# A change to a kernel

A Trainium2 kernel in raw Bass. Each change is traced through the code before it is run; then its result is given, and at the end why.

## The inputs

From the reference program:

~~~python
D_MODEL = 1024
BATCH = 1
SEQ = 256
DEPTH = 2
N_A_LAYERS = DEPTH // 2
N_B_LAYERS = DEPTH - N_A_LAYERS
NSA_HEADS = 16
NSA_HEAD_DIM = D_MODEL // NSA_HEADS
NSA_KV_GROUPS = 2
NSA_HEADS_PER_GROUP = NSA_HEADS // NSA_KV_GROUPS
NSA_KV_WIDTH = NSA_KV_GROUPS * NSA_HEAD_DIM
NSA_GATE_WIDTH = 3 * NSA_HEADS
NSA_IN_WIDTH = D_MODEL + 6 * NSA_KV_WIDTH + NSA_GATE_WIDTH
CMP_BLOCK = 32
CMP_STRIDE = 16
CMP_MLP_HIDDEN = 128
SLC_BLOCK = 64
SLC_TOPK = 16
WINDOW = 512
NSA_Q_BLOCK = 64
FORCE_BONUS = 1000.0
DIFF_HEADS = 8
DIFF_HEAD_DIM = D_MODEL // (2 * DIFF_HEADS)
DIFF_V_DIM = 2 * DIFF_HEAD_DIM
DIFF_Q_BLOCK = 128
ROPE_THETA = 500000.0
ROPE_FRACTION = 4
D_FF = 2816
DEEPNORM_ALPHA = (2 * DEPTH) ** 0.25
DEEPNORM_BETA = (8 * DEPTH) ** -0.25
NORM_EPS = 1e-5
NEG = -1e30
kernel_name = 'yoco_nsa_diffattn_macaron_deepnorm'
~~~

The reference program's inputs, by name, type and shape:

~~~text
x: float32 [1, 256, 1024]
ffn1_w_gate: float32 [2, 1024, 2816]
ffn1_w_up: float32 [2, 1024, 2816]
ffn1_w_down: float32 [2, 2816, 1024]
ffn2_w_gate: float32 [2, 1024, 2816]
ffn2_w_up: float32 [2, 1024, 2816]
ffn2_w_down: float32 [2, 2816, 1024]
ln_g: float32 [2, 3, 1024]
ln_b: float32 [2, 3, 1024]
a_w_in: float32 [1, 1024, 1840]
a_cmp_pos_k: float32 [1, 32, 64]
a_cmp_w1_k: float32 [1, 2048, 128]
a_cmp_b1_k: float32 [1, 128]
a_cmp_w2_k: float32 [1, 128, 64]
a_cmp_pos_v: float32 [1, 32, 64]
a_cmp_w1_v: float32 [1, 2048, 128]
a_cmp_b1_v: float32 [1, 128]
a_cmp_w2_v: float32 [1, 128, 64]
a_w_out: float32 [1, 1024, 1024]
b_w_kv_shared: float32 [1024, 2048]
b_w_q: float32 [1, 1024, 1024]
b_lambda_q1: float32 [1, 64]
b_lambda_k1: float32 [1, 64]
b_lambda_q2: float32 [1, 64]
b_lambda_k2: float32 [1, 64]
b_subln_g: float32 [1, 128]
b_w_out: float32 [1, 1024, 1024]
~~~

## The kernel

This version passes the check below. Parts that the changes do not touch are left out, as marked.

~~~python
from contextlib import ExitStack
import concourse.bass as bass
from concourse import mybir
F32 = mybir.dt.float32
F32R = mybir.dt.float32r
BF16 = mybir.dt.bfloat16
ALU = mybir.AluOpType
ACT = mybir.ActivationFunctionType
AX = mybir.AxisListType
P = 128
SEQ, D, FF, DEPTH = 256, 1024, 2816, 2
TOKS = SEQ // P
KT = D // P
FT = FF // P
NSA_HEADS, NSA_GROUPS, DH = 16, 2, 64
CMP_BLOCK, CMP_STRIDE, HID = 32, 16, 128
# ... lines 17 to 19 left out
ROT = DH // 4
KV_COLS = 6 * NSA_GROUPS * DH + 3 * NSA_HEADS
# ... lines 22 to 44 left out
    for tok in range(TOKS):
# ... lines 46 to 55 left out
DIFF_NORM_STEP = {0: 6, 1: 8, 2: 12}
OUT_HIGH_STEPS = {8: (0,), 9: (1, 2), 10: (3,), 11: (4, 5), 12: (6,), 13: (7,)}
OUT_LOW_STEPS = {9: (0,), 10: (1, 2), 11: (3,), 12: (4, 5), 13: (6,), 14: (7,)}
# ... lines 59 to 65 stand in the diff
             6: ((("qr", 1, 2),), (("qr", 1, 3),))}
DIFF_QUERY_STEPS = {0: (4, 5), 1: (6,), 2: (7,)}
def job_steps(jobs):
# ... lines 69 to 78 left out
def count_events():
    unit, fill, turn = {}, {}, []
# ... lines 81 to 85 left out
    for stage in STAGES:
        groups = ("first", "down") if stage.startswith("ffn") else range(2) if stage in ("nsa_in", "kv") else range(1)
        for g in groups:
            for tok in range(TOKS):
                fill[stage, g, tok] = e
# ... lines 91 to 106 stand in the diff
                if tr:
                    turn.append(("p", "nsa", i - 2))
                if i in PCT_STEPS:
                    turn.append(("pc", PCT_STEPS.index(i)))
                for part in LATE_PARTS["nsa"].get(i, ()):
                    turn.append(("qr", "nsa", 1, part))
                if i in TILE0_DONE["nsa"]:
                    turn.append(("x", "nsa_o", 0, TILE0_DONE["nsa"].index(i)))
            pair("x", "nsa_o", 1)
        if stage == "diff_q":
            turn.extend([(name, "diff", tok, part) for name, tok, part in DIFF_EARLY])
            for i, _, tr, pv in job_steps(DIFF_JOBS):
                first, second = DIFF_LATE.get(i, ((), ()))
                turn.extend([(name, "diff", tok, part) for name, tok, part in first])
                if tr:
                    turn.append(("p", "diff", i - 2))
                turn.extend([(name, "diff", tok, part) for name, tok, part in second])
                if i in TILE0_DONE["diff"]:
                    turn.append(("x", "diff_o", 0, TILE0_DONE["diff"].index(i)))
            pair("x", "diff_o", 1)
        if stage in NORM_OF and stage != "ffn3":
# ... lines 128 to 134 stand in the diff
        in_stage = 4 if g == "first" else UNITS_FFN
    else:
# ... lines 137 to 151 left out
def build_program(nc, x_in, x_turned, const, squares_in, w_gate_up, w_downs, ln_g, ln_b, w_in, w_out_a,
                  cmp_pos, cmp_w1, cmp_b1, cmp_w2, w_kv, w_q, lambdas, subln_g, w_out_b, out):
    with ExitStack() as ctx:
        def sb(name, shape, dt=F32, scope=ctx):
            return scope.enter_context(nc.sbuf_tensor(name, shape, dt))
        def sem(name):
            return ctx.enter_context(nc.semaphore(name))
# ... lines 159 to 164 left out
        xt_hi, xt_lo = xt[:, 0], xt[:, 1]
# ... lines 166 to 169 left out
        id_r = sb("id_r", [P, P + DH], F32R)
# ... lines 171 to 174 left out
        w2_sb = sb("w2_sb", [P, 2, DH])
        w2k2 = sb("w2k2", [P, 2, DH])
        lam_in = sb("lam_in", [P, 4, DH])
# ... lines 178 to 191 left out
        with late:
            k_nat = sb("k_nat", [P, TOKS, D], scope=late)
# ... lines 194 to 202 left out
        nsa = ExitStack()
        with nsa:
            kv_a = sb("kv_a", [P, TOKS, KV_COLS], scope=nsa)
            nq = sb("nq", [P, TOKS, D], scope=nsa)
            nqs = sb("nqs", [P, NSA_HEADS, SEQ], F32R, nsa)
            nks = sb("nks", [P, 2, 2, NSA_GROUPS, SEQ], F32R, nsa)
            blk = sb("blk", [P, 2, CMP_BLOCK // 2, NSA_GROUPS * N_CMP], scope=nsa)
            w1v = sb("w1v", [P, CMP_BLOCK // 2, HID], scope=nsa)
# ... lines 211 to 213 left out
            vcb = sb("vcb", [P, NSA_GROUPS, 8, DH], scope=nsa)
# ... lines 215 to 219 left out
        lam_pr = y[:, 0, 0:2 * DH].rearrange("p (a d) -> p a d", d=DH)
# ... lines 221 to 223 left out
        dq = k_nat
        nqt = y[:].rearrange("p t (k s) -> p (t k) s", s=SEQ)
# ... lines 226 to 239 stand in the diff
        acc = ctx.enter_context(nc.psum_tensor("acc", [P, 4, 512], F32))
        trb = ctx.enter_context(nc.psum_tensor("trb", [P, 2, 512], F32))
        aux = ctx.enter_context(nc.psum_tensor("aux", [P, 2, 512], F32))
        half_gate, half_up = [aux[:]], [acc[:, 0:2]]
        full_gate, full_up = [trb[:], acc[:, 0:2]], [aux[:], acc[:, 2:4]]
# ... lines 245 to 276 left out
        tr_full = sem("tr_full")
        tr_hi = sem("tr_hi")
        tr_free = [sem(f"tr_free{bank}") for bank in range(2)]
        beside_hi = sem("beside_hi")
        beside_ready = sem("beside_ready")
# ... lines 282 to 288 left out
        rope_done = sem("rope_done")
# ... lines 290 to 292 left out
        cmp_ready = sem("cmp_ready")
# ... lines 294 to 316 left out
        swap = id_r[:, DH:DH + P]
# ... lines 318 to 334 left out
        def _(sp):
# ... lines 336 to 343 left out
            def load_ffn(stage):
# ... lines 345 to 355 left out
                def first_group():
                    def turned(part):
# ... lines 358 to 407 left out
        def _(pool):
# ... lines 409 to 419 left out
            def load_norm(k):
                if k:
                    pool.wait_ge(x_ready, 2 * k)
                if k in (1, 4):
                    kind, jobs = ("nsa", NSA_JOBS) if k == 1 else ("diff", DIFF_JOBS)
                    pool.wait_ge(tr_full, TURN_OF["p", kind, len(jobs) - 1] + 1)
# ... lines 426 to 443 left out
            def split_unit(n, quarters=range(4)):
# ... lines 445 to 447 left out
                for q in quarters:
                    part = slice(q * k * c // 4, (q + 1) * k * c // 4)
                    hi = w_hi[:, slot, part]
# ... lines 451 to 467 left out
            pool.dma_start(w1v[:], cmp_w1[1].rearrange("(l p) h -> p l h", p=P)).then_inc(w1_in, 16)
            for tok in range(TOKS):
# ... lines 470 to 472 left out
                ins.then_inc(rope_done, 1)
                pool.wait_ge(rope_done, tok + 1)
            for tok in range(TOKS):
                pool.wait_ge(acc_free, FILL_OF["nsa_in", 1, tok] + 1)
                pool.wait_ge(tr_full, TURN_OF["q", tok, 1] + 1)
                if tok:
                    pool.wait_ge(rope_done, 3)
                rotate(heads_of(nq, tok, 0, 16), tok, 16).then_inc(rope_done, 1)
# ... lines 481 to 485 left out
            for tok in range(TOKS):
                pool.wait_ge(acc_free, FILL_OF["kv", 0, tok] + 1)
                if tok:
                    pool.wait_ge(rope_done, 5)
                rotate(heads_of(k_nat, tok, 0, 16), tok, 16).then_inc(rope_done, 1)
            load_norm(3)
            inverse_root(3)
            def rotate_queries(tok, half):
# ... lines 494 to 497 left out
                pool.wait_ge(rope_done, 6 + 2 * tok + half)
                rotate(heads_of(dq, tok, half * 512, 8), tok, 8).then_inc(rope_done, 1)
            def swap_keys(tok):
                for half in range(2):
                    for part in (2 * half, 2 * half + 1):
                        t = TURN_OF["kr", "diff", tok, part]
                        pool.wait_ge(tr_free[t % 2], t // 2 + 1)
                    at = slice(8 * half, 8 * half + 8), slice(tok * P, (tok + 1) * P)
                    for to, of in ((0, DH), (DH, 0)):
                        pool.dma_start(dks[to:to + DH, 1, at[0], at[1]], dks[of:of + DH, 0, at[0], at[1]]).then_inc(
# ... lines 508 to 525 left out
        def _(act):
            def split_unit(n, slot, in_count, used):
# ... lines 528 to 531 left out
                act.activation(w_hi[:, slot, 0:k * c], raw[:, slot, 0:k * c], ACT.Copy).then_inc(hi_ready, 1)
# ... lines 533 to 535 left out
            def high_part(name, dst):
                act.wait_ge(tr_full, TURN_OF[name] + 1)
                turned = trb[:, TURN_OF[name] % 2].rearrange("p (k c) -> p k c", c=P)
                if name[1] == "diff_o":
                    act.activation(dst, turned, ACT.Copy, scale=sub_g[:, 0:1]).then_inc(tr_hi, 1)
                else:
                    act.activation(dst, turned, ACT.Copy).then_inc(tr_hi, 1)
            def copy_turned(name, dst):
                t = TURN_OF[name]
                act.wait_ge(tr_full, t + 1)
                act.activation(dst, trb[:, t % 2].rearrange("p (k c) -> p k c", c=P), ACT.Copy).then_inc(
                    tr_free[t % 2], 1)
# ... lines 548 to 554 stand in the diff
                        ins = act.activation(dst[:, 2 * m:2 * m + 2], src[:, m], ACT.Copy)
                else:
                    ins = act.activation(dst, src, ACT.Copy)
                ins.then_inc(beside_hi, 1)
# ... lines 559 to 565 left out
            def ffn_stage(stage, pending):
# ... lines 567 to 574 left out
                def wide_high(parts, count, kt):
                    for part in range(parts):
                        act.wait_ge(wide_gated, count + part)
                        act.activation(ht_hi[:, bass.ds(kt + 2 * part, 2), :],
                                       h_nat[:, part].rearrange("p (k s) -> p k s", s=SEQ), ACT.Copy).then_inc(wide_hi, 1)
# ... lines 580 to 613 left out
            def exps(kind, jobs, i, base):
# ... lines 615 to 618 left out
                if i >= 3:
                    act.wait_ge(tr_full, TURN_OF["p", kind, i - 3] + 1)
# ... lines 621 to 629 left out
            def copy_p(kind, j):
                copy_turned(("p", kind, j), turned_probs[:, j % 2].rearrange("p (k c) -> p k c", c=P))
            def copy_joined(j):
                t = TURN_OF["p", "diff", j]
                act.wait_ge(tr_full, t + 1)
                act.activation(turned_probs[:, j % 2, 0:2 * P], trb[:, t % 2, 0:2 * P], ACT.Copy).then_inc(
                    tr_free[t % 2], 1)
# ... lines 637 to 643 left out
            def split_parts(n, parts):
# ... lines 645 to 647 left out
                for q in parts:
                    part = slice(q * k * c // 4, (q + 1) * k * c // 4)
                    act.activation(w_hi[:, slot, part], raw[:, slot, part], ACT.Copy).then_inc(
                        out_hi, 1)
            def split_piece(j, k):
                part = slice(k * 512, (k + 1) * 512)
                act.wait_ge(piece_in[j][k], 16)
                act.activation(w_hi[:, j, part], raw[:, j, part], ACT.Copy).then_inc(piece_hi, 1)
            def turned_high(part):
                kts = slice(2 * part, 2 * part + 2)
                act.wait_ge(turned_in[part], 16)
                act.activation(xt_hi[:, kts], x_raw[:, kts], ACT.Copy).then_inc(turned_hi, 1)
# ... lines 660 to 669 left out
            def duplicate(tok):
                act.wait_ge(acc_free, FILL_OF["nsa_in", 0, tok] + 1)
                for j, c in enumerate((KC, VC)):
                    src = kv_a[:, tok, c:c + 2 * DH].rearrange("p (g d) -> p g d", d=DH).unsqueeze(2)
                    ins = act.activation(y[:, tok, j * 256:(j + 1) * 256].rearrange("p (g r d) -> p g r d", g=2, r=2),
                                         bc(src, P, 2, 2, DH), ACT.Copy)
# ... lines 676 to 680 left out
            for k in range(2):
                split_beside(k)
            act.wait_ge(small_in, 80)
            for b in range(2):
                act.wait_ge(hid_full, b + 1)
                act.activation(hid[:, b, :], aux[:, b, 0:2 * N_CMP], ACT.Gelu_apprx_tanh,
# ... lines 687 to 701 stand in the diff
            compressed_exp(0)
            for i, sc, tr, pv in job_steps(NSA_JOBS):
                if tr:
                    copy_p("nsa", i - 2)
                for part in LATE_PARTS["nsa"].get(i, ()):
                    copy_heads(("qr", "nsa"), 1, part, nqs)
                if sc:
                    exps("nsa", NSA_JOBS, i, 0)
# ... lines 710 to 716 stand in the diff
            n0 = UNIT_OF["nsa_out"]
            deviations("nsa_out", 0)
# ... lines 719 to 723 left out
            n0 = UNIT_OF["kv"]
            x_high("ffn1", 1)
# ... lines 726 to 732 stand in the diff
            act.activation(lam[:, 0:2], lam[:, 0:2], ACT.Exp).then_inc(lam_exp, 1)
            def copy_keys_or_queries(name, tok, part):
                copy_heads((name, "diff"), tok, part, {"kr": dks[:, 0], "qr": dqs}[name])
# ... lines 736 to 748 stand in the diff
                    copy_keys_or_queries(name, tok, part)
                if sc:
                    exps("diff", DIFF_JOBS, i, len(NSA_JOBS))
                if tr:
                    copy_joined(i - 2)
# ... lines 754 to 760 stand in the diff
                    squares_of(DIFF_JOBS[pv][0])
            x_high("diff_o", 1)
# ... lines 763 to 772 left out
        def _(dve):
# ... lines 774 to 778 left out
            def split_unit(n, slot, ready):
                dve.wait_ge(hi_ready, ready)
                k, c = unit_shape(n)
                dve.tensor_tensor(w_lo[:, slot, 0:k * c], raw[:, slot, 0:k * c],
                                  w_hi[:, slot, 0:k * c].bitcast(F32), ALU.subtract).then_inc(lo_ready, 1)
# ... lines 784 to 786 left out
            def low_part(name, hi, lo):
                t = TURN_OF[name]
                dve.wait_ge(tr_hi, SPLIT_OF[name] + 1)
                turned = trb[:, t % 2].rearrange("p (k c) -> p k c", c=P)
                if name[1] == "diff_o":
                    dve.scalar_tensor_tensor(lo, turned, sub_g[:, 0:1], hi.bitcast(F32), ALU.mult,
                                             ALU.subtract).then_inc(tr_free[t % 2], 1)
                else:
                    dve.tensor_tensor(lo, turned, hi.bitcast(F32), ALU.subtract).then_inc(tr_free[t % 2], 1)
            def x_low(of, tok, parts=range(2)):
                for part in parts:
                    at = slice(4 * part, 4 * part + 4), slice(tok * P, (tok + 1) * P)
                    low_part(("x", of, tok, part), xt_hi[:, at[0], at[1]], xt_lo[:, at[0], at[1]])
            def split_beside(k):
                dve.wait_ge(beside_hi, k + 1)
                hi, lo, src = beside[k][:, :, 0, :], beside[k][:, :, 1, :], rotated[k]
                if len(src.shape) == 4:
                    for m in range(2):
                        ins = dve.tensor_tensor(lo[:, 2 * m:2 * m + 2], src[:, m],
                                                hi[:, 2 * m:2 * m + 2].bitcast(F32), ALU.subtract)
                else:
                    ins = dve.tensor_tensor(lo, src, hi.bitcast(F32), ALU.subtract)
                ins.then_inc(beside_ready, 1)
            def copy_turned(name, dst, k=4):
                t = TURN_OF[name]
                dve.wait_ge(tr_full, t + 1)
                dve.tensor_copy(dst, trb[:, t % 2].rearrange("p (k c) -> p k c", k=k)).then_inc(tr_free[t % 2], 1)
            def norm(stage, tok, meanwhile=None):
# ... lines 815 to 827 left out
                link(dve.scalar_tensor_tensor(x[:, tok, :], y[:, tok, :], total[:, tok, 1:2], norm_gb[:, 0, :],
                                              ALU.subtract, ALU.mult))
# ... lines 830 to 834 left out
            def ffn_stage(stage, pending):
# ... lines 836 to 841 left out
                def summed(to, pairs, done):
                    for part, banks in enumerate(pairs):
                        dve.tensor_reduce(to[:, part].rearrange("p (b s) -> p b s", s=SEQ),
                                          banks.rearrange("p b (a s) -> p b s a", a=2), AX.X, ALU.add).then_inc(done, 1)
                def wide_gates(pairs, used):
# ... lines 847 to 858 left out
                def wide_low(parts, count, kt):
                    for part in range(parts):
                        dve.wait_ge(wide_hi, count + part)
                        dve.tensor_tensor(ht_lo[:, bass.ds(kt + 2 * part, 2), :],
                                          h_nat[:, part].rearrange("p (k s) -> p k s", s=SEQ),
                                          ht_hi[:, bass.ds(kt + 2 * part, 2), :].bitcast(F32),
                                          ALU.subtract).then_inc(wide_done, 1)
# ... lines 866 to 878 left out
                for tok in range(TOKS):
                    at = slice(0, 4), slice(tok * P, (tok + 1) * P)
# ... lines 881 to 907 left out
            def last_norm():
# ... lines 909 to 925 left out
                for cols in halves:
                    ins = dve.scalar_tensor_tensor(y[:, tok, cols], y[:, tok, cols], mean_var[:, tok, 0:1],
                                                   norm_gb[:, 0, cols], ALU.subtract, ALU.mult)
# ... lines 929 to 946 left out
            def split_piece(j, k):
                part = slice(k * 512, (k + 1) * 512)
                dve.wait_ge(piece_hi, 4 * j + k + 1)
                dve.tensor_tensor(w_lo[:, j, part], raw[:, j, part], w_hi[:, j, part].bitcast(F32),
                                  ALU.subtract).then_inc(piece_lo, 1)
            def turned_low(part):
                kts = slice(2 * part, 2 * part + 2)
                dve.wait_ge(turned_hi, part + 1)
                dve.tensor_tensor(xt_lo[:, kts], x_raw[:, kts], xt_hi[:, kts].bitcast(F32), ALU.subtract)
            dve.memset(diag_bf[:], 1.0).then_inc(warm_ready, 1)
            for j in range(4):
# ... lines 958 to 963 left out
                if j == 2:
# ... lines 965 to 967 left out
                    dve.tensor_copy(id_r[:, P:P + DH], squares[:, 0:DH]).then_inc(masks_ready, 1)
# ... lines 969 to 984 left out
            for b in range(2):
                if b:
                    for k in range(2):
                        split_beside(k)
                t = TURN_OF["kc", b]
                dve.wait_ge(tr_full, t + 1)
                for g in range(NSA_GROUPS):
                    for r in range(2):
                        rr = slice(r * DH, (r + 1) * DH)
                        lanes = trb[rr, t % 2, g * SEQ:(g + 1) * SEQ].rearrange("p (c l r) -> p c l r", l=8, r=2)
                        for a in range(2):
                            ins = dve.tensor_tensor(
                                blk[rr, b, 8 * a:8 * a + 8, g * N_CMP:(g + 1) * N_CMP],
                                lanes[:, a:a + N_CMP, :, r].rearrange("p c l -> p l c"),
                                bc(pos_sb[rr, b, 8 * a:8 * a + 8].unsqueeze(2), DH, 8, N_CMP), ALU.add)
                ins.then_inc(tr_free[t % 2], 1)
            def queries_out(tok):
                filled(dve, "nsa_in", 1, tok)
                dve.tensor_scalar(nq[:, tok, :], acc[:, 2 * tok:2 * tok + 2].rearrange("p a c -> p (a c)"),
                                  DH ** -0.5, None, ALU.mult).then_inc(acc_free, 1)
# ... lines 1005 to 1010 stand in the diff
            for g in range(NSA_GROUPS):
# ... lines 1012 to 1017 stand in the diff
                ins = dve.tensor_copy(kcb[rr, :, r, 0:N_CMP],
                                      aux[rr, 0, 64:64 + 2 * N_CMP].rearrange("p (g c) -> p g c", g=2))
            ins.then_inc(cmp_ready, 1)
            dve.wait_ge(cmp_full, 2)
            heads8 = cst[:, C_HEAD:C_HEAD + 8].unsqueeze(2)
            for g in range(NSA_GROUPS):
# ... lines 1024 to 1030 stand in the diff
            dve.reciprocal(gates, gates)
            queries_out(1)
            def compressed_shift(tok):
# ... lines 1034 to 1038 left out
                dve.tensor_tensor(cs[:, tok], cs[:, tok], bc(cmax[:, tok, :].unsqueeze(2), P, NSA_HEADS, 16),
                                  ALU.subtract).then_inc(cs_shifted, 1)
            def copy_compressed(tok):
                t = TURN_OF["pc", tok]
                dve.wait_ge(tr_full, t + 1)
                dve.tensor_copy(pct[:, 2 * tok:2 * tok + 2], trb[:, t % 2, 0:2 * P].rearrange("p (k c) -> p k c", k=2)).then_inc(
                    tr_free[t % 2], 1)
# ... lines 1046 to 1051 left out
            def mix_views(turn):
                tok, g = NSA_TURNS[turn]
                o = nq[:, tok, g * 8 * DH:(g * 8 + 8) * DH].rearrange("p (h d) -> p h d", d=DH)
                return [o] + [b.rearrange("p (h d) -> p h d", d=DH) for b in branch]
# ... lines 1056 to 1060 left out
            def nsa_mix(turn):
                tok, g = NSA_TURNS[turn]
                h0 = g * 8
                heads = slice(h0, h0 + 8)
# ... lines 1065 to 1071 left out
                for j, (to, (bank, f)) in enumerate(zip(dst, parts)):
# ... lines 1073 to 1076 left out
                    ins = dve.tensor_tensor(to, bank.rearrange("p (h d) -> p h d", d=DH),
                                            bc(f.unsqueeze(2), P, 8, DH), ALU.mult)
# ... lines 1079 to 1082 left out
            for i, sc, tr, pv in job_steps(NSA_JOBS):
# ... lines 1084 to 1088 left out
                    nsa_add(NSA_JOBS[pv - 1][0])
                if i == 0:
                    copy_queries(1)
# ... lines 1092 to 1098 stand in the diff
                    nsa_mix(NSA_JOBS[pv][0])
                if i in TILE0_DONE["nsa"]:
                    x_low("nsa_o", 0, [TILE0_DONE["nsa"].index(i)])
# ... lines 1102 to 1107 left out
            for tok in range(TOKS):
                filled(dve, "kv", 0, tok)
                dve.tensor_copy(k_nat[:, tok, :], acc[:, 2 * tok:2 * tok + 2].rearrange("p a c -> p (a c)")).then_inc(
# ... lines 1111 to 1119 left out
            def copy_heads(name, tok, part):
                dst = {"kr": dks[:, 0], "qr": dqs}[name]
                copy_turned((name, "diff", tok, part), dst[:, 4 * part:4 * part + 4, tok * P:(tok + 1) * P])
            def diff_queries_out(tok, half):
                if half == 1:
                    filled(dve, "diff_q", 0, tok)
                elif tok == 0:
# ... lines 1127 to 1133 stand in the diff
                slot, (k, c) = n % SLOTS, unit_shape(n)
                for q in parts:
                    part = slice(q * k * c // 4, (q + 1) * k * c // 4)
                    dve.wait_ge(out_hi, 4 * (n - n0 - 4) + q + 1)
                    if q == 3:
                        dve.wait_ge(lo_ready, n)
                    ins = dve.tensor_tensor(w_lo[:, slot, part], raw[:, slot, part], w_hi[:, slot, part].bitcast(F32),
# ... lines 1141 to 1153 stand in the diff
            dve.tensor_scalar(lam[:, 3:4], lam[:, 2:3], LAMBDA_INIT, None, ALU.subtract)
# ... lines 1155 to 1170 stand in the diff
                width = P * (tok + 1)
                hs = slice(heads[0], heads[-1] + 1)
# ... lines 1173 to 1176 left out
                for k, h in enumerate(heads):
# ... lines 1178 to 1194 left out
            for i, sc, tr, pv in job_steps(DIFF_JOBS):
# ... lines 1196 to 1201 left out
                if i and i - 1 < len(DIFF_JOBS):
                    join_maps(i - 1)
# ... lines 1204 to 1210 stand in the diff
                    if i == DIFF_NORM_STEP[turn]:
                        diff_norm(turn)
# ... lines 1213 to 1222 left out
        def _(pe):
            def three(out_ap, s_hi, s_lo, hi, lo, first, last):
                pe.matmul(out_ap, s_hi, hi, start=first, stop=False)
                pe.matmul(out_ap, s_hi, lo, start=False, stop=False)
                return pe.matmul(out_ap, s_lo, hi, start=False, stop=last)
            def columns_unit(n, j, tok, inner=None):
                hi, lo = weights(w_hi, n), weights(w_lo, n)
                cols = hi.shape[2]
                for k in range(4):
                    if inner and k in inner:
                        inner[k]()
                    kt = 4 * (j % 2) + k
                    ins = three(acc[:, 2 * tok + j // 2, 0:cols], xt_hi[:, kt, tok * P:(tok + 1) * P],
                                xt_lo[:, kt, tok * P:(tok + 1) * P], hi[:, k, :], lo[:, k, :], kt == 0, kt == KT - 1)
                return ins
            def rows_unit(s_hi, s_lo, tiles):
                def emit(n, j, tok, halves=range(2)):
                    hi, lo = weights(w_hi, n), weights(w_lo, n)
                    for k in range(2):
                        kt = 2 * j + k
                        sh, sl = (s[:, kt, tok * P:(tok + 1) * P] for s in (s_hi, s_lo))
                        for c in halves:
                            cols = slice(c * 512, (c + 1) * 512)
                            ins = three(acc[:, 2 * tok + c], sh, sl, hi[:, k, cols], lo[:, k, cols], kt == 0,
# ... lines 1247 to 1249 left out
            def run_units(tok, n0, js, emit, ready=None, between=None, inner=None):
                for pos, j in enumerate(js):
# ... lines 1252 to 1256 left out
                    ins = emit(n, j, tok, inner[pos]) if inner and pos in inner else emit(n, j, tok)
# ... lines 1258 to 1260 left out
            def turn_blocks(t, bank, blocks, wait):
                if wait is not None:
                    pe.wait_ge(tr_free[bank], wait)
                for j, b in enumerate(blocks):
                    ins = pe.transpose(trb[:, bank, j * P:(j + 1) * P], b, ident)
                ins.then_inc(tr_full, 1)
            def turn(name, blocks):
                t = TURN_OF[name]
                turn_blocks(t, t % 2, blocks, t // 2 if t >= 2 else None)
# ... lines 1270 to 1275 left out
            def copied(*name):
                t = TURN_OF[name]
                pe.wait_ge(tr_free[t % 2], t // 2 + 1)
# ... lines 1279 to 1284 left out
            def group(tok, e, n0, js, emit, between=None, operand=None, inner=None):
                open_acc(e)
                between = dict(between or {})
                if operand is not None:
                    copied(*operand, 0)
                    second = 1 if emit is columns_unit else 2
                    then = between.get(second)
                    between[second] = lambda: (then and then(), copied(*operand, 1))
                finish(tok, run_units(tok, n0, js, emit, between=between, inner=inner))
            def wide_unit(n, half, banks, second_banks=None):
                hi, lo = weights(w_hi, n), weights(w_lo, n)
                for b, bank in enumerate(banks):
# ... lines 1297 to 1305 left out
            def first_groups(n0, e0):
                for j in range(4):
                    if j == 3:
                        pe.wait_ge(masks_ready, 2)
                    hi, lo = weights(w_hi, n0 + j), weights(w_lo, n0 + j)
# ... lines 1311 to 1385 left out
            def last_quarters(n, j):
                hi, lo = weights(w_hi, n), weights(w_lo, n)
# ... lines 1388 to 1398 left out
            def nsa_out_stage():
                n0, e = UNIT_OF["nsa_out"], FILL_OF["nsa_out", 0, 0]
                emit = rows_unit(xt_hi, xt_lo, KT)
                def turn_o():
                    pe.wait_ge(turn_mixed, len(NSA_TURNS))
                    turn_wide(("x", "nsa_o", 1), nq[:, 1, :])
# ... lines 1405 to 1409 left out
            def scores(jobs, i, bank, q_t, key_t):
# ... lines 1411 to 1415 left out
                for k, (h, m) in enumerate(maps):
# ... lines 1417 to 1427 left out
            def values(kind, jobs, j, v_of, width, first, per_turn):
# ... lines 1429 to 1431 left out
                copied("p", kind, j)
# ... lines 1433 to 1453 left out
            def turn_kr(m):
                pe.wait_ge(beside_ready, 2)
                turn(("kr", m), [beside[tok][:, 2 * m + g].rearrange("p s d -> p (s d)").bitcast(F32)
                                 for g in range(NSA_GROUPS) for tok in range(TOKS)])
            def swap_halves(name, of, src):
                t = TURN_OF[name]
                copied(*of)
                pe.wait_ge(tr_free[t % 2], t // 2)
                pe.matmul(trb[:, t % 2], swap, src, start=True, stop=True).then_inc(tr_full, 1)
            def hidden(b, k, of):
                if k == 0:
                    copied("kc", b)
                    pe.wait_ge(w1_in, 32)
                w = w1k if b == 0 else w1v[:]
                pairs = CMP_BLOCK // 2
                for pair in range(k * pairs // of, (k + 1) * pairs // of):
                    ins = pe.matmul(aux[:, b, 0:2 * N_CMP], w[:, pair, :], blk[:, b, pair, :], start=(pair == 0),
                                    stop=(pair == pairs - 1))
                if k == of - 1:
                    ins.then_inc(hid_full, 1)
            def second_layer():
                pe.wait_ge(hid_ready, 1)
                pe.matmul(aux[:, 0, 64:64 + 2 * N_CMP], w2k2[:].rearrange("p r d -> p (r d)"), hid[:, 0, :],
                          start=True, stop=True).then_inc(cmp_full, 1)
                pe.wait_ge(cmp_ready, 1)
                for g in range(NSA_GROUPS):
                    ins = pe.matmul(aux[:, 1, 64 + g * DH:64 + (g + 1) * DH],
                                    hid_rep[:, g].rearrange("p h c -> p (h c)"), w2_sb[:, 1, :], start=True, stop=True)
                ins.then_inc(cmp_full, 1)
            def turn_q(tok):
                pe.wait_ge(acc_free, FILL_OF["nsa_in", 1, tok] + 1)
                turn_wide(("q", tok), nq[:, tok, :])
            def turn_heads(name, tok, part, k):
# ... lines 1487 to 1492 stand in the diff
                        copied("q", tok, part)
                    if tok == 0:
                        pe.wait_ge(cmp_ready, 3)
                for pair in pairs:
                    ins = pe.matmul(aux[:, tok, pair * 32:(pair + 1) * 32], nqt[:, pair, tok * P:(tok + 1) * P],
                                    kcb[:, pair // 4].rearrange("p r c -> p (r c)"), start=True, stop=True)
                if pairs[-1] == NSA_HEADS // 2 - 1:
                    ins.then_inc(cs_full, 1)
            e = FILL_OF["nsa_in", 0, 0]
            group(0, e, n0, range(4), columns_unit, None, ("x", "ffn0", 0), {3: {2: lambda: turn_x("ffn0", 1)}})
            group(1, e + 1, n0, range(4), columns_unit, None, ("x", "ffn0", 1))
            group(0, e + 2, n0 + 4, range(4), columns_unit, {2: lambda: turn_kc(0), 3: lambda: turn_kc(1)},
# ... lines 1505 to 1517 stand in the diff
                    pe.wait_ge(cmp_read, turn_no)
                else:
                    pe.wait_ge(cs_copied, 2)
                if g == 0:
                    copied("pc", tok)
                pe.matmul(aux[:, 1], pct[:, 2 * tok + g, :], vcb[:, g].rearrange("p h d -> p (h d)"), start=True,
                          stop=True).then_inc(cmp_out, 1)
                if turn_no:
                    pe.wait_ge(turn_read, turn_no)
# ... lines 1527 to 1534 stand in the diff
                    pe.wait_ge(exp_done, i - 2)
                both_maps(i)
            def both_maps(i):
# ... lines 1538 to 1541 left out
                for k, h in enumerate(heads):
                    both = bank[:, 2 * k * P:2 * (k + 1) * P] if tok == 0 else bank
                    both = both.rearrange("p (m c) -> p m c", m=2)
                    for part in range(2):
                        ins = pe.matmul(both, nqs[:, h, tok * P:(tok + 1) * P],
                                        nks[:, part, :, h // 8, 0:P * (tok + 1)], start=(tok == 1 and part == 0),
# ... lines 1548 to 1551 left out
            for i, sc, tr, pv in job_steps(NSA_JOBS):
                if i == 0:
                    for m in range(2):
                        copied("ks", m)
# ... lines 1556 to 1561 left out
                if i in SECOND_COMPRESSED:
                    compressed_scores(1, SECOND_COMPRESSED[i])
                if tr:
                    turn_p("nsa", i - 2, 0)
                if i in PCT_STEPS:
                    tok = PCT_STEPS.index(i)
# ... lines 1568 to 1574 stand in the diff
                    values("nsa", NSA_JOBS, pv,
                           lambda h, m, kb: kv_a[:, kb, (VS, VW)[m] + (h // 8) * DH:(VS, VW)[m] + (h // 8 + 1) * DH],
                           DH, nsa_first, 8)
                if i in TILE0_DONE["nsa"]:
                    half = TILE0_DONE["nsa"].index(i)
                    pe.wait_ge(turn_mixed, half + 1)
                    turn_wide(("x", "nsa_o", 0), nq[:, 0, :], [half])
# ... lines 1582 to 1585 left out
            group(1, e + 1, n0, range(4), columns_unit, None, ("x", "ffn1", 1))
            group(0, e + 2, n0 + 4, range(4), columns_unit)
            group(1, e + 3, n0 + 4, range(4), columns_unit)
# ... lines 1589 to 1595 stand in the diff
            def query_piece(kt):
                n = n0 + 2 + kt // 4
                ins = three(acc[:, 3], xt_hi[:, kt, P:2 * P], xt_lo[:, kt, P:2 * P], weights(w_hi, n)[:, kt % 4],
# ... lines 1599 to 1603 left out
            copied("x", "ffn2", 0, 0)
            run_units(0, n0, (0,), columns_unit)
            copied("x", "ffn2", 0, 1)
            run_units(0, n0, (1,), columns_unit).then_inc(half_query_full, 1)
            finish(0, run_units(0, n0, (2, 3), columns_unit, inner={1: {2: lambda: turn_x("ffn2", 1)}}))
            open_acc(e + 1)
            copied("x", "ffn2", 1, 0)
            run_units(1, n0, (0,), columns_unit, inner={0: {1: early[0], 3: early[1]}})
            copied("x", "ffn2", 1, 1)
            run_units(1, n0, (1,), columns_unit, inner={0: {k: early[2 + k] for k in range(4)}})
# ... lines 1614 to 1621 left out
            def diff_values(j):
# ... lines 1623 to 1629 left out
                copied("p", "diff", j)
# ... lines 1631 to 1639 left out
            def diff_out_piece(kt):
# ... lines 1641 to 1643 left out
                if kt % 4 == 0:
                    copied("x", "diff_o", 0, kt // 4)
                pe.wait_ge(lo_ready, n + 1)
                for c in range(2):
                    cols = slice(c * 512, (c + 1) * 512)
                    ins = three(acc[:, c], xt_hi[:, kt, 0:P], xt_lo[:, kt, 0:P], weights(w_hi, n)[:, kt % 2, cols],
# ... lines 1650 to 1652 left out
            for i, sc, tr, pv in job_steps(DIFF_JOBS):
                if i in (0, 2, 4, 8):
                    tok, half = i // 4 > 0, int(i in (2, 8))
                    for m in range(2):
                        copied("qr", "diff", int(tok), 2 * half + m)
# ... lines 1658 to 1700 left out
    half = ROT // 2
    inv = np.float32(500000.0) ** (-np.arange(half, dtype=np.float32) * np.float32(2.0) / np.float32(ROT))
    ang = np.arange(SEQ, dtype=np.float32)[:, None] * inv[None, :].astype(np.float32)
    for tok in range(TOKS):
# ... lines 1705 to 1759 left out
~~~

## The check

Each version is built for the chip and then run in the instruction-level simulator with its race detector on. The run must end, and the outputs must be finite and agree with the reference within bounds. A version can fail by a data race, a semaphore race, a deadlock, NaN or inf, wrong values, a read of memory that it has not written, or a refusal by the build. The simulator fills memory that was never written with NaN and refuses most reads of bytes that still belong to an earlier tile. The race detector takes semaphore waits and drains, with what follows from them, as order. Queue order serves between TensorE's matmuls and transposes, except in the row-tile case below; on another engine it does not order a compute instruction's write after an earlier compute instruction's read, whatever the distance. It also counts as data races, when nothing orders them, two engines on one PSUM bank and 32-partition quadrant, reads included; two matmuls from different row tiles of one tiling mode into one bank and quadrant; and two Pool instructions in which different Q7 cores both read or both write the same 16 partitions, the cores being counted from each operand's start partition. A wait on an engine's compute instruction covers its earlier compute instructions. Most reads of SBUF or PSUM bytes last written under another tensor's name are refused, padding included.

## Change 1, to the kernel above

~~~diff
--- before.py
+++ after.py
@@ -59,7 +59,7 @@
 DIFF_OUT_STEPS = {9: (0,), 10: (1,), 11: (2,), 12: (3,), 13: (4,)}
 PCT_STEPS = (3, 7)
 COMPRESSED_SHARE_STEPS = (2, 13)
-SECOND_COMPRESSED = {2: range(0, 3), 3: range(3, 6), 4: range(6, 8)}
+SECOND_COMPRESSED = {3: range(0, 4), 4: range(4, 8)}
 LATE_PARTS = {"nsa": {6: (0,), 9: (1,), 11: (2,), 13: (3,)}}
 DIFF_EARLY = [("kr", tok, part) for tok in range(TOKS) for part in range(4)] + [("qr", 0, 0), ("qr", 0, 1)]
 DIFF_LATE = {0: ((("qr", 0, 2),), (("qr", 0, 3),)), 2: ((("qr", 1, 0),), (("qr", 1, 1),)),
@@ -91,16 +91,15 @@
                 e += 1
     def pair(*name):
         turn.extend([(*name, 0), (*name, 1)])
-    def four(*name):
-        turn.extend([(*name, part) for part in range(4)])
     for stage in STAGES:
         if stage.startswith("ffn"):
             pair("h", stage)
         if stage == "nsa_in":
             turn.extend([("kc", 0), ("kc", 1)])
             pair("q", 0)
-            turn.extend([("kr", 0), ("kr", 1), ("ks", 0), ("ks", 1)])
-            four("qr", "nsa", 0)
+            turn.extend([("kr", 0), ("kr", 1)])
+            pair("qr", "nsa", 0)
+            turn.extend([("ks", 0), ("ks", 1)])
             for i, _, tr, pv in job_steps(NSA_JOBS):
                 if i == 0:
                     pair("q", 1)
@@ -128,7 +127,7 @@
             for tok in range(TOKS):
                 pair("x", stage, tok)
     return unit, fill, {name: i for i, name in enumerate(turn)}, {
-        name: i for i, name in enumerate([t for t in turn if t[0] in "xh"])}
+        name: i for i, name in enumerate([t for t in turn if t[0] in "xh" or t[:3] == ("qr", "nsa", 0)])}
 UNIT_OF, FILL_OF, TURN_OF, SPLIT_OF = count_events()
 def units_through(stage, g):
     if stage.startswith("ffn"):
@@ -226,14 +225,18 @@
         def flat(t):
             return t[:].rearrange("p a b -> p (a b)")
         beside = [v[:, a:a + 2 * DH * h].rearrange("p (h s d) -> p h s d", s=2, d=DH) for v, a, h in (
-            (flat(nqs), 0, 4), (flat(nqs), 2048, 4), (flat(w1v).bitcast(F32R), 0, 16), (flat(xt_lo), 0, 16),
+            (flat(nqs), 0, 4), (flat(nqs), 2048, 4), (flat(xt_lo), 0, 16),
             (flat(dqs), 0, 16), (flat(dqs), 2048, 16), (flat(y).bitcast(F32R), 0, 8), (flat(y).bitcast(F32R), 1024, 8))] + [
                 v[:, :, 0:P].rearrange("p h (s d) -> p h s d", s=2) for v in (xt_lo, xt_hi)]
         rotated = [kv_a[:, tok, KS:KS + 512].rearrange("p (m g d) -> p m g d", m=2, d=DH)[:, :, 0:2, :]
                    for tok in range(TOKS)] + [v[:, tok, :].rearrange("p (h d) -> p h d", d=DH)
-                                              for v in (nq, k_nat) for tok in range(TOKS)] + [
+                                              for v, tok in ((nq, 1), (k_nat, 0), (k_nat, 1))] + [
                        dq[:, tok, half * 512:(half + 1) * 512].rearrange("p (h d) -> p h d", d=DH)
                        for tok in range(TOKS) for half in range(2)]
+        def stacked(part):
+            at = [slice(8 * part + r, 8 * part + 8, 2) for r in range(2)]
+            top, low = slice(0, DH), slice(DH, P)
+            return [(top, nqs[top, at[0], 0:P], nqs[low, at[0], 0:P]), (low, nqs[low, at[1], 0:P], nqs[top, at[1], 0:P])]
         x_raw = k_nat[:].rearrange("p t (k s) -> p (t k) s", s=SEQ)
         turned_probs = y[:, 0, :].rearrange("p (a c) -> p a c", a=2)
         branch = [y[:, 1, 0:512], y[:, 1, 512:1024]]
@@ -548,7 +551,7 @@
             def copy_heads(name, tok, part, dst):
                 copy_turned((*name, tok, part), dst[:, 4 * part:4 * part + 4, tok * P:(tok + 1) * P])
             def split_beside(k):
-                act.wait_ge(rope_done, k + 1)
+                act.wait_ge(rope_done, k + 1 if k < 2 else k + 2)
                 dst, src = beside[k][:, :, 0, :], rotated[k]
                 if len(src.shape) == 4:
                     for m in range(2):
@@ -687,15 +690,21 @@
                                bias=b1_sb[:, b:b + 1]).then_inc(hid_ready, 1)
             for j in range(2):
                 copy_turned(("kr", j), nks[:, 0, j].rearrange("p g (t c) -> p (g t) c", c=P))
-            split_beside(2)
-            for j in range(2):
-                copy_turned(("ks", j), nks[:, 1, j].rearrange("p g (t c) -> p (g t) c", c=P))
+            def queries_high(part):
+                t = TURN_OF["qr", "nsa", 0, part]
+                act.wait_ge(tr_full, t + 1)
+                turned = trb[:, t % 2].rearrange("p (k c) -> p k c", c=P)
+                for at, hi, lo in stacked(part):
+                    ins = act.activation(hi, turned[at], ACT.Copy)
+                ins.then_inc(tr_hi, 1)
+            for part in range(2):
+                queries_high(part)
             act.wait_ge(acc_free, FILL_OF["nsa_in", 0, 1] + 1)
             for tok in range(TOKS):
                 ins = act.activation(gate[:, tok, :], kv_a[:, tok, GT:GT + 48], ACT.Exp, scale=-1.0)
             ins.then_inc(gate_exp, 1)
-            for part in range(4):
-                copy_heads(("qr", "nsa"), 0, part, nqs)
+            for j in range(2):
+                copy_turned(("ks", j), nks[:, 1, j].rearrange("p g (t c) -> p (g t) c", c=P))
             def compressed_exp(tok):
                 act.wait_ge(cs_shifted, tok + 1)
                 act.activation(cs[:, tok], cs[:, tok], ACT.Exp).then_inc(cexp_done, 1)
@@ -710,7 +719,7 @@
                 if i == 5:
                     compressed_exp(1)
                 if i == 3:
-                    split_beside(3)
+                    split_beside(2)
                 if i in TILE0_DONE["nsa"]:
                     x_high("nsa_o", 0, [TILE0_DONE["nsa"].index(i)])
             x_high("nsa_o", 1)
@@ -726,7 +735,7 @@
             split_units(n0 + 4, n0 + 12)
             ffn_stage("ffn2", lambda: None)
             n0 = UNIT_OF["diff_q"]
-            for k in range(4, 6):
+            for k in range(3, 5):
                 split_beside(k)
             x_high("ffn2", 1)
             act.wait_ge(lam_sum, 1)
@@ -736,13 +745,13 @@
             copy_keys_or_queries("kr", 0, 0)
             split_parts(n0 + 4, (0, 1))
             copy_keys_or_queries("kr", 0, 2)
-            split_beside(6)
+            split_beside(5)
             copy_keys_or_queries("kr", 1, 0)
             split_parts(n0 + 4, (2, 3))
             copy_keys_or_queries("kr", 1, 2)
+            split_beside(6)
+            copy_keys_or_queries("qr", 0, 0)
             split_beside(7)
-            copy_keys_or_queries("qr", 0, 0)
-            split_beside(8)
             split_parts(n0 + 5, range(4))
             for i, sc, tr, pv in job_steps(DIFF_JOBS):
                 for name, tok, part in DIFF_LATE.get(i, ((), ()))[0]:
@@ -754,7 +763,7 @@
                 if i in TILE0_DONE["diff"]:
                     x_high("diff_o", 0, [TILE0_DONE["diff"].index(i)])
                 if i == 3:
-                    split_beside(9)
+                    split_beside(8)
                 for q in OUT_HIGH_STEPS.get(i, ()):
                     split_parts(n0 + 6 + q // 4, (q % 4,))
                 if pv >= 0 and DIFF_JOBS[pv][3]:
@@ -1005,6 +1014,13 @@
             def copy_queries(tok):
                 for part in range(2):
                     copy_turned(("q", tok, part), nqt[:, 4 * part:4 * part + 4, tok * P:(tok + 1) * P])
+            def queries_low(part):
+                t = TURN_OF["qr", "nsa", 0, part]
+                dve.wait_ge(tr_hi, SPLIT_OF["qr", "nsa", 0, part] + 1)
+                turned = trb[:, t % 2].rearrange("p (k c) -> p k c", c=P)
+                for at, hi, lo in stacked(part):
+                    ins = dve.tensor_tensor(lo, turned[at], hi.bitcast(F32), ALU.subtract)
+                ins.then_inc(tr_free[t % 2], 1)
             queries_out(0)
             copy_queries(0)
             dve.wait_ge(hid_ready, 2)
@@ -1012,6 +1028,8 @@
                 ins = dve.tensor_copy(hid_rep[:, g, :, 0:N_CMP],
                                       bc(hid[:, 1:2, g * N_CMP:(g + 1) * N_CMP], P, 8, N_CMP))
             ins.then_inc(cmp_ready, 1)
+            for part in range(2):
+                queries_low(part)
             dve.wait_ge(cmp_full, 1)
             for r in range(2):
                 rr = slice(r * DH, (r + 1) * DH)
@@ -1024,7 +1042,6 @@
                 ins = dve.tensor_tensor(vcb[:, g], bc(aux[:, 1, 64 + g * DH:64 + (g + 1) * DH].unsqueeze(1), P, 8, DH),
                                         bc(heads8, P, 8, DH), ALU.mult)
             ins.then_inc(cmp_ready, 1)
-            split_beside(2)
             dve.wait_ge(gate_exp, 1)
             gates = gate[:].rearrange("p t c -> p (t c)")
             link(dve.tensor_scalar(gates, gates, 1.0, None, ALU.add))
@@ -1092,7 +1109,7 @@
                 if i in COMPRESSED_SHARE_STEPS:
                     compressed_share(COMPRESSED_SHARE_STEPS.index(i))
                 if i == 4:
-                    split_beside(3)
+                    split_beside(2)
                 if i == 5:
                     compressed_shift(1)
                 if pv >= 0 and NSA_JOBS[pv][3]:
@@ -1127,7 +1144,7 @@
                     dve.wait_ge(half_query_full, 1)
                 else:
                     dve.wait_ge(unit_used, n0 + 2)
-                dve.wait_ge(beside_ready, 5 + tok)
+                dve.wait_ge(beside_ready, 4 + tok)
                 dve.tensor_scalar(dq[:, tok, half * 512:(half + 1) * 512], acc[:, 2 * tok + half], DH ** -0.5, None,
                                   ALU.mult).then_inc(acc_free if half else half_query_out, 1)
             def split_parts(n, parts):
@@ -1141,13 +1158,13 @@
                                             ALU.subtract)
                 if q == 3:
                     ins.then_inc(lo_ready, 1)
-            split_beside(4)
+            split_beside(3)
             diff_queries_out(0, 0)
             x_low("ffn2", 1)
             link(dve.tensor_tensor(lam_pr, lam_in[:, 0:4:2, :], lam_in[:, 1:4:2, :], ALU.mult))
             dve.tensor_reduce(lam[:, 0:2], lam_pr, AX.X, ALU.add).then_inc(lam_sum, 1)
             diff_queries_out(0, 1)
-            split_beside(5)
+            split_beside(4)
             copy_heads("kr", 0, 1)
             dve.wait_ge(lam_exp, 1)
             link(dve.tensor_tensor(lam[:, 2:3], lam[:, 1:2], lam[:, 0:1], ALU.subtract))
@@ -1155,16 +1172,16 @@
             dve.tensor_scalar(sub_g[:], sub_g[:], 1.0 - LAMBDA_INIT, None, ALU.mult)
             split_parts(n0 + 4, (0,))
             copy_heads("kr", 0, 3)
-            split_beside(6)
+            split_beside(5)
             split_parts(n0 + 4, (1,))
             copy_heads("kr", 1, 1)
             diff_queries_out(1, 0)
             split_parts(n0 + 4, (2,))
             copy_heads("kr", 1, 3)
-            split_beside(7)
+            split_beside(6)
             split_parts(n0 + 4, (3,))
             copy_heads("qr", 0, 1)
-            split_beside(8)
+            split_beside(7)
             split_parts(n0 + 5, (0,))
             def join_maps(i):
                 _, tok, heads, _ = DIFF_JOBS[i]
@@ -1204,7 +1221,7 @@
                 for name, tok, part in DIFF_LATE.get(i, ((), ()))[1]:
                     copy_heads(name, tok, part)
                 if i == 5:
-                    split_beside(9)
+                    split_beside(8)
                 if i == 2:
                     diff_queries_out(1, 1)
                 for turn in range(len(DIFF_TURNS) - 1):
@@ -1487,6 +1504,9 @@
                 pe.wait_ge(beside_ready, k + 1)
                 turn((*name, tok, part), [beside[k][:, 4 * part + j].rearrange("p s d -> p (s d)").bitcast(F32)
                                           for j in range(4)])
+            def turn_queries(half):
+                pe.wait_ge(rope_done, 3)
+                turn(("qr", "nsa", 0, half), [nq[:, 0, half * 512 + j * P:half * 512 + (j + 1) * P] for j in range(4)])
             def compressed_scores(tok, pairs=range(NSA_HEADS // 2)):
                 if pairs[0] == 0:
                     for part in range(2):
@@ -1505,13 +1525,12 @@
                   inner={3: {k: lambda k=k: hidden(0, k, 4) for k in range(4)}})
             group(1, e + 3, n0 + 4, range(4), columns_unit,
                   {1: lambda: turn_q(0), 2: lambda: (turn_kr(0), turn_kr(1)),
-                   3: lambda: (second_layer(), *(swap_halves(("ks", m), ("kr", m),
-                                                             nks[:, 0, m].rearrange("p g t -> p (g t)"))
-                                                 for m in range(2)))},
-                  inner={j: {k: lambda j=j, k=k: hidden(1, 4 * j + k, 8) for k in range(4)} for j in range(2)})
+                   3: second_layer},
+                  inner={**{j: {k: lambda j=j, k=k: hidden(1, 4 * j + k, 8) for k in range(4)} for j in range(2)},
+                         2: {2 + half: lambda half=half: turn_queries(half) for half in range(2)},
+                         3: {1 + m: lambda m=m: swap_halves(("ks", m), ("kr", m), nks[:, 0, m].rearrange("p g t -> p (g t)"))
+                             for m in range(2)}})
             compressed_scores(0)
-            for part in range(4):
-                turn_heads(("qr", "nsa"), 0, part, 2)
             def nsa_first(turn_no):
                 tok, g = NSA_TURNS[turn_no]
                 if turn_no:
@@ -1527,8 +1546,8 @@
             pe.wait_ge(masks_ready, 2)
             pe.wait_ge(acc_free, e + 3)
             def nsa_scores(i):
-                if i < 8 and i % 2 == 0:
-                    copied("qr", "nsa", 0, i // 2)
+                if i in (0, 4):
+                    copied("qr", "nsa", 0, i // 4)
                 if 8 <= i < 24 and i % 4 == 0:
                     copied("qr", "nsa", 1, i // 4 - 2)
                 if i >= 3:
@@ -1568,7 +1587,7 @@
                     pe.wait_ge(cexp_done, tok + 1)
                     turn(("pc", tok), [cs[:, tok, 8 * g:8 * g + 8].rearrange("p h c -> p (h c)") for g in range(NSA_GROUPS)])
                 for part in LATE_PARTS["nsa"].get(i, ()):
-                    turn_heads(("qr", "nsa"), 1, part, 3)
+                    turn_heads(("qr", "nsa"), 1, part, 2)
                 if ends_turn_at(NSA_JOBS, pv - 1) and i + 1 < len(NSA_JOBS):
                     nsa_scores(i + 1)
                 if pv >= 0:
@@ -1589,7 +1608,7 @@
             ffn_stage("ffn2", lambda: None, ("x", "ffn1"), True)
             n0, e = UNIT_OF["diff_q"], FILL_OF["diff_q", 0, 0]
             def diff_turn(name, tok, part):
-                k, at = (4 + tok, part) if name == "kr" else (6 + 2 * tok + part // 2, part % 2)
+                k, at = (3 + tok, part) if name == "kr" else (5 + 2 * tok + part // 2, part % 2)
                 pe.wait_ge(beside_ready, k + 1)
                 turn((name, "diff", tok, part), [beside[k][:, 4 * at + j].rearrange("p s d -> p (s d)").bitcast(F32)
                                                  for j in range(4)])
~~~

### Trace

1. Hunks in order.
 - `SECOND_COMPRESSED`: tok 1 compressed scores move from steps 2, 3, 4 (pairs 0-2, 3-5, 6-7) to steps 3, 4 (pairs 0-3, 4-7). They read `nqt` (a view of `y`) and write `aux[:, 1]`.
 - `count_events`: tok 0 "qr" turns go from four to two and come before "ks". `SPLIT_OF` also counts them. This touches the `trb` banks, `tr_free` and `tr_hi`.
 - `beside`/`rotated`: the `w1v` entry and nq tok 0 are dropped, and later indices fall by one. `stacked` is new and views `nqs`.
 - ACT: `rope_done` thresholds, `queries_high`, "ks" copies after the gate exponentials, renumbered splits.
 - DVE: `queries_low`, `split_beside(2)` removed, renumbered splits, `beside_ready` at 4 + tok.
 - PE: `turn_queries`, new inner hooks, `copied("qr", ...)` at i 0 and 4, k = 2 for late heads, `diff_turn` indices.

2. Turn order. The table gives kc0, kc1, q0.0, q0.1, kr0, kr1, qr0, qr1, ks0, ks1. In group `e + 3`, PE emits `turn_q(0)`, the two `turn_kr`, the two `turn_queries` in unit 2 (k = 2, 3), then in unit 3 `second_layer` and the swaps at k = 1, 2. The orders agree. Each qr and ks turn takes the same bank parity as its predecessor pair, and each waits for `t // 2` frees. ACT frees kr and DVE frees qr, and neither free can pass its predecessor.

3. Deadlock around `turn_queries`? It waits `rope_done` 3. Pool's nq tok 0 rotation needs `acc_free` from `queries_out(0)` (group `e + 2`) and `tr_full` of q0.1, both earlier on PE. ACT passes both GELUs because `hidden(1, ...)` ends in unit 1, then copies kr0 and kr1 and reaches `queries_high`. DVE increments `cmp_ready` for `hid_rep` before `queries_low`, and PE's `second_layer` comes after qr1, so `cmp_full` is not needed earlier. ks0 waits for DVE's free of qr0, which needs only `tr_hi`. No cycle.

4. `tr_hi` counting. The filter adds exactly ("qr", "nsa", 0, 0) and (…, 1). Names starting "kr" or "p" do not match "xh". ACT emits these increments between the ffn0 x turns and the nsa_o ones, in turn order. The counts agree.

5. `stacked` layout. Transposing 128 columns of nq puts the even head on partitions 0-63 and the odd head on 64-127. Even heads get high on top and low parts below; odd heads get the reverse. `both_maps` multiplies by `nks` parts 0 and 1, the second with halves swapped. The sum over both parts has hi·hi, hi·lo, lo·hi and lo·lo either way round. Values hold. The low-part op has one PSUM input and one SBUF input, and writes fp32-sized SBUF elements, which is legal.

6. Does `queries_high` overwrite `beside[0]` or `beside[1]` in `nqs` while PE still transposes them? ACT has already waited `tr_full` for kr0 and kr1 in `copy_turned`, so both reads are complete. DVE follows through `tr_hi`. Closed.

7. Renumbering. `rope_done` reaches 4 for nq tok 1, 5 and 6 for `k_nat`, and 7 onward for dq. k = 2 waits 4, k = 3 waits 5, k = 5 waits 7. ACT and DVE both run k = 0..8 in order. `diff_turn` with 3 + tok and 5 + 2·tok + part // 2 lands on dqs, y, xt_lo and xt_hi entries correctly. `diff_queries_out` needs `k_nat` tok split: k = 3 gives `beside_ready` 4. Correct. Any other `beside_ready` wait in left-out lines is not visible.

8. `copied("qr", "nsa", 0, i // 4)` at i = 0 and 4. The earlier code had four heads per part and a wait every two jobs, so two heads per job. Eight heads per part means a wait every four jobs. Correct.

9. Moved compressed scores. Who else owns the bytes that `compressed_scores(1, ...)` reads? `nqt = y[:].rearrange("p t (k s) -> p (t k) s", s=SEQ)` puts pairs 0-3 in `y[:, 0, :]`, with pair k at columns 256k to 256k + 255. For tok 1, pair 0 is columns 128-255 and pair 1 is columns 384-511. `turned_probs = y[:, 0, :].rearrange("p (a c) -> p a c", a=2)` is the same storage: half 0 is columns 0-511 (pairs 0, 1) and half 1 is 512-1023 (pairs 2, 3).

10. Who writes it, and when? ACT's `copy_p("nsa", i - 2)` writes half `j % 2`. At step 2 it is `copy_p("nsa", 0)`, columns 0-511, after `tr_full` for ("p", "nsa", 0). PE issues that turn as `turn_p("nsa", i - 2, 0)` at step 2, after the `if i in SECOND_COMPRESSED` block.
 - Before the change, step 2 had pairs 0-2 issued ahead of `turn_p` 0, and step 3 had pairs 3-5 ahead of `turn_p` 1, whose copy takes columns 512-1023. Each read therefore preceded the `tr_full` that released its overwriter.
 - After the change, step 2 issues no compressed scores. `turn_p` 0 raises `tr_full`, ACT may write columns 0-511, and only at step 3 does PE read pairs 0 and 1.

11. Can some wait order the two? `compressed_scores(1, range(0, 4))` calls `copied("q", 1, 0)` and `copied("q", 1, 1)`, satisfied by DVE's copies of step 0. These say nothing of ACT's probability copy. The visible wait in `nsa_scores(3)` is `exp_done` at i - 2 = 1, met by `exps` of job 0, which ACT issues before `copy_p` 0. The wait on p0's copy sits in `values` (`copied("p", kind, j)`), later on PE. Hence ACT's write and PE's matmul read of columns 128-255 and 384-511 are unordered. If a left-out wait did order the write first, pairs 0 and 1 would read probabilities and the values would be wrong. Pairs 2 and 3 stay safe at step 3, ahead of `turn_p` 1; pairs 4-7 lie in `y[:, 1]`, as before for 6 and 7.

12. Does the `aux` bank timing move? The last group is still at step 4, raising `cs_full` ahead of `compressed_shift(1)` at step 5. No change.

13. The query rebuild closes everywhere it can be followed. The rescheduled tok 1 compressed scores do not: their stationary operand in `y[:, 0]` is open to ACT's `copy_p("nsa", 0)` with no ordering wait. The race detector should report this unordered SBUF access; wrong values are the second possibility. The forecast is a data race.

Verdict before the run: it fails with a data race (chance of passing: 4 in 100).

### Result

The version failed with a data race.

~~~text
RaceCondition: Single-core race (core 0)
WRITE(y) without proper synchronization with prior op READ(y) which is PE instruction #1302, but this WRITE is only synchronized with PE instructions through #1296.
Prior Instruction I-4015 :  PE Matmult wait:S[tr_free1]>=9 out=[dt.float32@aux_set+512:[[1024, 128], [1, 32]]] in=[dt.float32@kcb_set:[[64, 128], [1, 32]], dt.float32@y_set+128:[[2048, 128], [1, 128]]] start_tensor_calc=True stop_tensor_calc=True tile_size=(128, 128) tile_position=(0, 0) 
Current Instruction I-949 : ACT Activation wait:S[tr_full]>=19 out=[dt.float32@y_set:[[2048, 128], [1, 512]]] in=[dt.float32@trb_set:[[1024, 128], [1, 512]], 0, 1, 0] func=ActivationFunctionType.Copy  update:S[tr_free0]++1
~~~

## Trying a fix

Steps 10 and 11 found this: PE #1302 is pair 0's read at y+128, behind `tr_free1` 9 for q 1.1 (turn 17). ACT's write of columns 0-511 is `copy_p("nsa", 0)`: turn 18, hence `tr_full` 19, covering PE through #1296 only. The `SECOND_COMPRESSED` line is at fault.

~~~diff
--- before.py
+++ after.py
@@ -60,5 +60,5 @@
 PCT_STEPS = (3, 7)
 COMPRESSED_SHARE_STEPS = (2, 13)
-SECOND_COMPRESSED = {3: range(0, 4), 4: range(4, 8)}
+SECOND_COMPRESSED = {2: range(0, 4), 3: range(4, 8)}
 LATE_PARTS = {"nsa": {6: (0,), 9: (1,), 11: (2,), 13: (3,)}}
 DIFF_EARLY = [("kr", tok, part) for tok in range(TOKS) for part in range(4)] + [("qr", 0, 0), ("qr", 0, 1)]
~~~

Pairs 0-3, all of `y[:, 0]`, are now read at step 2 before `turn_p` 0, so `tr_full` 19 covers them. Pairs 4-7 lie in `y[:, 1]` and are read no later than in the passing kernel. The two batches remain. `cs_full` comes one step earlier, still before `compressed_shift(1)`, with `aux[:, 1]` already in use at step 2. The race may have hidden a slip in the renumbered splits or a left-out wait, but a pass is likely. Chance of passing: 90 in 100.

The patched version passed the check.

The pass shows that with pairs 0-3 at step 2 the check finds no race, wrong value or deadlock in the simulator; the patched version was not run on a chip. It cures the fault by placement and adds no wait. It runs each batch one step earlier than the change did and keeps the two batches of four. The query rebuild and the renumbering passed only as part of the whole.

## Why change 1 failed

The deciding rule is in the check: a wait on an engine's compute instruction covers its earlier compute instructions, and so not a matmul that PE issues afterwards. Before the change, PE's issue order put these reads under ACT's `tr_full` wait; ACT had no other visible wait for them.

A chip could be harmed: the Trainium skill's overview says that the engines run in parallel and synchronize only through semaphores, so PE could multiply probabilities in place of queries (not run).

The trace in hindsight. The forecast was right, by the right cause. Steps 9 to 11 decided it, and they hold. Step 11 allowed that a left-out wait might order the write first; the message reports the read as the prior operation and the write as not synchronized with it, so no such wait held the read back. Step 7 left open any unseen `beside_ready` wait; the patched version keeps the renumbering and the query rebuild, and the check met no fault there. The wrong values of step 11 were the other outcome of the same overlap, which the patched version removes.

To carry over. When reads of a view are moved to a later pipeline step, find every other view of the same storage and check that each read is still issued before the signal that releases the overwriting engine, or that this engine waits for the read in another way.
